# A change to a kernel

A Trainium2 kernel in Tile. Each change is traced through the code before it is run; then its result is given, and at the end why.

## The inputs

From the reference program:

~~~python
D_MODEL = 1024
BATCH = 1
SEQ = 512
DEPTH = 1
HEAD_DIM = 64
DIFF_HEADS = 4
DIFF_QK = 2 * HEAD_DIM
DIFF_V = 2 * HEAD_DIM
DIFF_WIDTH = DIFF_HEADS * DIFF_V
SWA_Q_HEADS = 8
SWA_KV_HEADS = 2
SWA_GROUP = SWA_Q_HEADS // SWA_KV_HEADS
SWA_WIDTH = SWA_Q_HEADS * HEAD_DIM
WINDOW = 128
BLOCK = 128
MIX_WIDTH = DIFF_WIDTH + SWA_WIDTH
N_ATT_HEADS = SWA_Q_HEADS + DIFF_HEADS
COL_DQ = DIFF_HEADS * DIFF_QK
COL_DK = DIFF_HEADS * DIFF_QK
COL_DV = DIFF_HEADS * DIFF_V
COL_SQ = SWA_Q_HEADS * HEAD_DIM
COL_SK = SWA_KV_HEADS * HEAD_DIM
COL_SV = SWA_KV_HEADS * HEAD_DIM
IN_WIDTH = COL_DQ + COL_DK + COL_DV + COL_SQ + COL_SK + COL_SV
SPLITS = (COL_DQ, COL_DQ + COL_DK, COL_DQ + COL_DK + COL_DV, COL_DQ + COL_DK + COL_DV + COL_SQ, COL_DQ + COL_DK + COL_DV + COL_SQ + COL_SK)
PEER_HEADS = 8
N_KEYS = 128
N_EXPERTS = N_KEYS * N_KEYS
PEER_QUERY = 256
PEER_HALF = PEER_QUERY // 2
PEER_TOPK = 16
PEER_CHUNK = 128
LN_EPS = 1e-5
DEEPNORM_ALPHA = (2 * DEPTH) ** 0.25
def setup_inputs(seed: int = 0) -> dict:
    key = jax.random.key(seed)
    ks = jax.random.split(key, 20)
    f32 = jnp.float32
    def nrm(k, shape, s):
        return jax.random.normal(k, shape, f32) * s
    col = jnp.arange(IN_WIDTH)
    is_v = ((col >= SPLITS[1]) & (col < SPLITS[2])) | (col >= SPLITS[4])
    col_scale = jnp.where(is_v, DEEPNORM_BETA, 1.0).astype(f32)
    L, D = DEPTH, D_MODEL
    return {
        "x": nrm(ks[0], (BATCH, SEQ, D), 1.0),
        "c": nrm(ks[1], (BATCH, D), 1.0),
        "w_ada": nrm(ks[2], (L, D, 6 * D), D ** -0.5),
        "b_ada": nrm(ks[3], (L, 6 * D), 0.01),
        "w_in": nrm(ks[4], (L, D, IN_WIDTH), D ** -0.5) * col_scale,
        "lambda_q1": nrm(ks[5], (L, HEAD_DIM), 0.1),
        "lambda_k1": nrm(ks[6], (L, HEAD_DIM), 0.1),
        "lambda_q2": nrm(ks[7], (L, HEAD_DIM), 0.1),
        "lambda_k2": nrm(ks[8], (L, HEAD_DIM), 0.1),
        "subln_g": 1.0 + nrm(ks[9], (L, DIFF_V), 0.02),
        "sinks": nrm(ks[10], (L, SWA_Q_HEADS), 0.5),
        "w_out": nrm(ks[11], (L, MIX_WIDTH, D), MIX_WIDTH ** -0.5 * DEEPNORM_BETA),
        "ln1_g": 1.0 + nrm(ks[12], (L, D), 0.02),
        "ln1_b": nrm(ks[13], (L, D), 0.02),
        "w_pq": nrm(ks[14], (L, D, PEER_HEADS * PEER_QUERY), D ** -0.5),
        "sub_keys": nrm(ks[15], (L, PEER_HEADS, 2, N_KEYS, PEER_HALF), PEER_HALF ** -0.5),
        "u_tab": nrm(ks[16], (L, N_EXPERTS, D), D ** -0.5 * DEEPNORM_BETA),
        "v_tab": nrm(ks[17], (L, N_EXPERTS, D), DEEPNORM_BETA),
        "ln2_g": 1.0 + nrm(ks[18], (L, D), 0.02),
        "ln2_b": nrm(ks[19], (L, D), 0.02),
    }
def setup_inputs(seed=0):
    import zlib
    import numpy as np
    out = dict(_drawn_inputs(seed))
    spreads = {}
    factors = {'b_ada': 4.283,
     'lambda_q1': 8.0,
     'lambda_k1': 3.389,
     'lambda_q2': 4.881,
     'lambda_k2': 6.329,
     'subln_g': 7.271,
     'sinks': 5.878,
     'ln2_g': 2.909,
     'ln2_b': 2.842}
    for name, (base, spread) in spreads.items():
        noise = np.random.default_rng([zlib.crc32(name.encode()), seed]).standard_normal(out[name].shape)
        drawn = base * np.exp(spread * noise) if base else spread * noise
        out[name] = __import__('jax').numpy.asarray(drawn.astype(out[name].dtype))
    for name, factor in factors.items():
        out[name] = (out[name] * factor).astype(out[name].dtype)
    return out
~~~

## The kernel

This version passes the check below.

~~~python
import math
from contextlib import ExitStack
import numpy as np
import concourse.bass as bass
import concourse.tile as tile
from concourse import mybir
from concourse.masks import make_identity
from concourse._compat import with_exitstack
F32 = mybir.dt.float32
F32R = mybir.dt.float32r
BF = mybir.dt.bfloat16
I32 = mybir.dt.int32
U32 = mybir.dt.uint32
AF = mybir.ActivationFunctionType
OP = mybir.AluOpType
AX = mybir.AxisListType
P = 128
D = 1024
S = 512
NT = S // P
KB = D // P
H = 8
K16 = 16
NKEY = 128
DT = NT - 1
TD = DT * P
TG = 16
NTG = TD // TG
EPS = 1e-5
ALPHA = 2.0 ** 0.25
LAM0 = 0.8 - 0.6 * math.exp(-0.0)
LOWEST = -3.0e38
NB = 32
GB = 8
@with_exitstack
def layer(ctx: ExitStack, tc: tile.TileContext, A, out, dbg=None):
    nc = tc.nc
    dma = nc.sync.dma_start
    dbg = dbg or {}
    const = ctx.enter_context(tc.tile_pool(name="const", bufs=1))
    stream = ctx.enter_context(tc.tile_pool(name="stream", bufs=1))
    hpool = ctx.enter_context(tc.tile_pool(name="hpool", bufs=1))
    dram = ctx.enter_context(tc.tile_pool(name="dram", bufs=1, space=bass.MemoryType.DRAM))
    ident = const.tile([P, P], F32, name="ident")
    make_identity(nc, ident)
    iota = const.tile([P, P], F32, name="iota")
    dma(iota, A["iota"].partition_broadcast(P))
    mhalf = const.tile([P, 1], F32, name="mhalf")
    nc.vector.memset(mhalf, -0.5)
    modc = const.tile([P, 48], F32, name="modc")
    bada = const.tile([P, 48], F32, name="bada")
    dma(bada, A["b_ada"])
    x1_d = [dram.tile([P, D], F32, name=f"x1_d{t}") for t in range(NT)]
    h2_d = dram.tile([P, D], F32, name="h2_d")
    g2_d = dram.tile([1, D], F32, name="g2_d")
    a_d = [dram.tile([P, TD], F32, name=f"a_d{e}") for e in range(NB)]
    g_d = dram.tile([NTG, P, NKEY, TG], F32, name="g_d")
    def split(src, shape, eng_hi=None):
        hi = stream.tile(shape, F32R, name="hi", tag="hi", bufs=3)
        lo = stream.tile(shape, F32R, name="lo", tag="lo", bufs=3)
        nc.scalar.copy(hi, src)
        split.last = nc.vector.tensor_sub(lo, src, hi.bitcast(F32))
        return hi, lo
    def load_raw(src, shape):
        raw = stream.tile(shape, F32, name="raw", tag="raw", bufs=3)
        dma(raw, src)
        return raw
    def mm3(ps, lh, ll, rh, rl, first, last):
        nc.tensor.matmul(ps, lh, rh, start=first, stop=False)
        nc.tensor.matmul(ps, lh, rl, start=False, stop=False)
        nc.tensor.matmul(ps, ll, rh, start=False, stop=last)
    def rsqrt_eps(pool, src, n, scale=1.0):
        v = pool.tile([P, n], F32, name="rs_v", tag="rs_v", bufs=4)
        nc.vector.tensor_scalar(v, src, scale, EPS, op0=OP.mult, op1=OP.add)
        r = pool.tile([P, n], F32, name="rs_r", tag="rs_r", bufs=4)
        nc.gpsimd.tensor_tensor(r, v, mhalf.to_broadcast([P, n]), op=OP.pow)
        return r
    def normalize(pool, pre):
        st = pool.tile([P, 2, 6], F32, name="ln_st", tag="ln_st", bufs=2)
        for i in range(2):
            nc.vector.bn_stats(st[:, i, :], pre[:, i * 512:(i + 1) * 512])
        mv = pool.tile([P, 2], F32, name="ln_mv", tag="ln_mv", bufs=2)
        nc.vector.bn_aggr(mv, st)
        r = rsqrt_eps(pool, mv[:, 1:2], 1)
        nc.vector.tensor_scalar(pre, pre, mv[:, 0:1], r, op0=OP.subtract, op1=OP.mult)
    hh = hpool.tile([P, KB, S], F32R, name="hh", tag="hh")
    hl = hpool.tile([P, KB, S], F32R, name="hl", tag="hl")
    pro = ExitStack()
    psA = pro.enter_context(tc.tile_pool(name="psA", bufs=8, space=bass.MemoryType.PSUM))
    def bank(shape=None):
        t = psA.tile([P, 512], F32, name="bank", tag="bank", bufs=8)
        return t
    def row_of(pool, cols, name):
        row = pool.tile([P, D], F32, name=name, tag=name)
        for g in range(2):
            ps = bank()
            for i in range(4):
                k = g * 4 + i
                nc.tensor.matmul(ps[:, i * P:(i + 1) * P], cols[:, k:k + 1].to_broadcast([P, P]), ident,
                                 start=True, stop=True)
            nc.scalar.copy(row[:, g * 512:(g + 1) * 512], ps)
        return row
    at_stack = ExitStack()
    mixp = at_stack.enter_context(tc.tile_pool(name="mixp", bufs=1, reuse_waits="tile"))
    mh = mixp.tile([P, KB, S], F32R, name="mh")
    ml = mixp.tile([P, KB, S], F32R, name="ml")
    gp_stack = ExitStack()
    at = gp_stack.enter_context(tc.tile_pool(name="at", bufs=1, reuse_waits="tile"))
    pg = gp_stack.enter_context(tc.tile_pool(name="pg", bufs=1, reuse_waits="tile"))
    csil = pg.tile([P, D], F32, name="csil")
    dma(csil, A["c"].partition_broadcast(P))
    nc.scalar.activation(csil, csil, AF.Silu)
    scale1 = const.tile([P, KB], F32, name="scale1")
    scale2 = const.tile([P, KB], F32, name="scale2")
    def gemv(which, b):
        n = which * KB + b
        c1 = slice(n, n + 1)
        w = pg.tile([P, D], F32, name="wada", tag="wada", bufs=3)
        dma(w, A["w_adaT"][n])
        junk = pg.tile([P, D], F32, name="junk", tag="junk", bufs=1)
        nc.vector.scalar_tensor_tensor(junk, w, 1.0, csil, op0=OP.mult, op1=OP.mult, accum_out=modc[:, c1])
        if which in (1, 4):
            sc = scale1 if which == 1 else scale2
            nc.vector.tensor_scalar(sc[:, b:b + 1], modc[:, c1], bada[:, c1], 1.0, op0=OP.add, op1=OP.add)
        else:
            nc.vector.tensor_add(modc[:, c1], modc[:, c1], bada[:, c1])
    def rest_mod():
        for w in (2, 4, 3, 5):
            for b in range(KB):
                gemv(w, b)
                yield
    def cols(which):
        return modc[:, which * KB:(which + 1) * KB]
    def drain(g, n=None):
        i = 0
        while n is None or i < n:
            try:
                next(g)
            except StopIteration:
                return False
            i += 1
        return True
    rest = rest_mod()
    dvn = at.tile([P, NT, 640], F32, name="dvn")
    def proj_T(src, pool, name, tag, bufs):
        hi, lo = split(load_raw(src, [P, KB, P]), [P, KB, P])
        ps = bank()
        for k in range(KB):
            mm3(ps, hi[:, k, :], lo[:, k, :], hh[:, k, :], hl[:, k, :], k == 0, k == KB - 1)
            if k % 2:
                yield
        t = pool.tile([P, S], F32, name=name, tag=tag, bufs=bufs)
        nc.scalar.copy(t, ps)
        return t
    pe_order = ExitStack()
    pe_order.enter_context(tc.manual_schedule(engines={mybir.EngineType.PE}))
    pv = [bank() for _ in range(NT)]
    pt4 = [bank() for _ in range(4)]
    for c in range(4):
        for j in range(2):
            k = 2 * c + j
            gemv(1, k)
            gemv(0, k)
            xt = pg.tile([P, S], F32, name="xt", tag="xt", bufs=2)
            dma(xt, A["xT"][:, k, :])
            if j == 0:
                dv_hl = split(load_raw(A["w_dv"][c], [P, 2, 512]), [P, 2, 512])
                t4_hl = split(load_raw(A["w_k4"][c], [P, 2, 512]), [P, 2, 512])
            nc.vector.tensor_scalar(xt, xt, scale1[:, k:k + 1], modc[:, k:k + 1], op0=OP.mult, op1=OP.add)
            nc.scalar.copy(hh[:, k, :], xt)
            nc.vector.tensor_sub(hl[:, k, :], xt, hh[:, k, :].bitcast(F32))
            for t in range(NT):
                ts_ = slice(t * P, (t + 1) * P)
                mm3(pv[t], hh[:, k, ts_], hl[:, k, ts_], dv_hl[0][:, j, :], dv_hl[1][:, j, :], k == 0, k == KB - 1)
            for t in range(4):
                ts_ = slice(t * P, (t + 1) * P)
                mm3(pt4[t], t4_hl[0][:, j, ts_], t4_hl[1][:, j, ts_], hh[:, k, :], hl[:, k, :], k == 0, k == KB - 1)
    qk4 = []
    for t in range(4):
        q = at.tile([P, S], F32, name="qk", tag="qk", bufs=6)
        nc.scalar.copy(q, pt4[t])
        qk4.append(q)
    for t in range(NT):
        nc.scalar.copy(dvn[:, t, 0:512], pv[t])
    subg = at.tile([P, P], F32, name="subg")
    dma(subg, A["subln_g"].partition_broadcast(P))
    nc.vector.tensor_scalar_mul(subg, subg, 1.0 - LAM0)
    sink = at.tile([P, 8], F32, name="sink")
    dma(sink, A["sinks"].partition_broadcast(P))
    lv = at.tile([P, 4, 64], F32, name="lv")
    dma(lv, A["lam"].partition_broadcast(P))
    lj = at.tile([P, 64], F32, name="lj")
    ls = at.tile([P, 2], F32, name="ls")
    for i in range(2):
        nc.vector.scalar_tensor_tensor(lj, lv[:, 2 * i, :], 1.0, lv[:, 2 * i + 1, :], op0=OP.mult, op1=OP.mult,
                                       accum_out=ls[:, i:i + 1])
    nc.scalar.activation(ls, ls, AF.Exp)
    nlam = at.tile([P, 1], F32, name="nlam")
    nc.vector.scalar_tensor_tensor(nlam, ls[:, 1:2], -LAM0, ls[:, 0:1], op0=OP.add, op1=OP.subtract)
    def to_mix_T(k, m):
        ps = bank()
        for t in range(NT):
            nc.tensor.transpose(ps[:, t * P:(t + 1) * P], m[:, t, :], ident)
        nc.scalar.copy(mh[:, k, :], ps)
        nc.vector.tensor_sub(ml[:, k, :], ps, mh[:, k, :].bitcast(F32))
    def small(name, shape):
        return at.tile(shape, F32, name=name, tag=name, bufs=3)
    def diff_a(h, dq, dk):
        bias = at.tile([P, S], F32, name="dbias", tag="dbias", bufs=2)
        dma(bias, A["dbias"][h])
        mx, nmx, z, rz = (small(n, [P, 8]) for n in ("mx", "nmx", "z", "rz"))
        cc = small("cc", [P, NT])
        av = at.tile([P, 10, P], F32, name="a", tag="a", bufs=2)
        for qb in (3, 2, 1, 0):
            nk = (qb + 1) * P
            sm = []
            hs = slice(2 * qb, 2 * qb + 2)
            for m in range(2):
                j = 2 * qb + m
                rows = slice(64 * m, 64 * m + 64)
                ps = bank()
                nc.tensor.matmul(ps[:, :nk], dq[rows, qb * P:nk], dk[rows, :nk], start=True, stop=True)
                s = at.tile([P, S], F32, name="s", tag="s", bufs=4)
                nc.vector.tensor_tensor_reduce(s[:, :nk], ps[:, :nk], bias[:, (3 - qb) * P:], op0=OP.add, op1=OP.max,
                                               scale=0.125, scalar=LOWEST, accum_out=mx[:, j:j + 1])
                sm.append(s)
            fill()
            nc.vector.tensor_scalar_mul(nmx[:, hs], mx[:, hs], -1.0)
            for m in range(2):
                j = 2 * qb + m
                nc.scalar.activation(sm[m][:, :nk], sm[m][:, :nk], AF.Exp, bias=nmx[:, j:j + 1],
                                     accum_out=z[:, j:j + 1])
            nc.vector.reciprocal(rz[:, hs], z[:, hs])
            nc.vector.scalar_tensor_tensor(cc[:, qb:qb + 1], z[:, 2 * qb:2 * qb + 1], rz[:, 2 * qb + 1:2 * qb + 2],
                                           nlam, op0=OP.mult, op1=OP.mult)
            o0 = qb * (qb + 1) // 2
            a = av[:, o0:o0 + qb + 1, :].rearrange("p k c -> p (k c)")
            nc.vector.scalar_tensor_tensor(a, sm[1][:, :nk], cc[:, qb:qb + 1], sm[0][:, :nk],
                                           op0=OP.mult, op1=OP.add)
        return av, rz
    def diff_av(h, po, qb, aT):
        for kb in range(qb + 1):
            nc.tensor.matmul(po[:, qb * P:(qb + 1) * P], aT[:, kb * P:(kb + 1) * P],
                             dvn[:, kb, h * P:(h + 1) * P], start=(kb == 0), stop=(kb == qb))
    def diff_b(h, st):
        av, rz = st
        pend = None
        ss = small("ss", [P, NT])
        o = at.tile([P, NT, P], F32, name="o", tag="o", bufs=2)
        po = bank()
        for qb in (3, 2, 1, 0):
            nk = (qb + 1) * P
            o0 = qb * (qb + 1) // 2
            pt = bank()
            for kb in range(qb + 1):
                nc.tensor.transpose(pt[:, kb * P:(kb + 1) * P], av[:, o0 + kb, :], ident)
            aT = at.tile([P, S], F32, name="aT", tag="aT", bufs=3)
            nc.scalar.copy(aT[:, :nk], pt[:, :nk])
            fill()
            if pend:
                diff_av(h, po, *pend)
            pend = (qb, aT)
        fill()
        diff_av(h, po, *pend)
        for qb in range(NT):
            oj = at.tile([P, P], F32, name="oj", tag="oj", bufs=1)
            nc.scalar.activation(o[:, qb, :], po[:, qb * P:(qb + 1) * P], AF.Copy, scale=rz[:, 2 * qb:2 * qb + 1])
            nc.scalar.activation(oj, o[:, qb, :], AF.Square, accum_out=ss[:, qb:qb + 1])
        r = rsqrt_eps(at, ss, NT, 1.0 / P)
        for qb in range(NT):
            nc.vector.scalar_tensor_tensor(o[:, qb, :], o[:, qb, :], r[:, qb:qb + 1], subg, op0=OP.mult, op1=OP.mult)
        return h, o
    def swa_a(j, sq, sk):
        bias = at.tile([P, 2, 256], F32, name="wbias", tag="wbias", bufs=2)
        for g in range(2):
            dma(bias[:, g, :], A["wbias"][j + 4 * g])
        mx, nmx, z, rz, es = (small(n, [P, NT, 2]) for n in ("mx", "nmx", "z", "rz", "es"))
        sk2 = sink[:, j:j + 5:4]
        av = at.tile([P, NT, 2, 256], F32, name="a", tag="a", bufs=2)
        for qb in range(NT):
            k0 = max(qb - 1, 0)
            nk = (qb + 1 - k0) * P
            s = av[:, qb]
            ps = bank()
            for g in range(2):
                rows = slice(64 * g, 64 * g + 64)
                pg_ = ps[:, g * 256:g * 256 + nk]
                nc.tensor.matmul(pg_, sq[rows, qb * P:(qb + 1) * P], sk[rows, k0 * P:(qb + 1) * P],
                                 start=True, stop=True)
                nc.vector.tensor_tensor_reduce(s[:, g, :nk], pg_, bias[:, g, 256 - nk:], op0=OP.add, op1=OP.max,
                                               scale=0.125, scalar=LOWEST, accum_out=mx[:, qb, g:g + 1])
            if qb % 2:
                fill()
            nc.vector.tensor_max(mx[:, qb, :], mx[:, qb, :], sk2)
            nc.vector.tensor_scalar_mul(nmx[:, qb, :], mx[:, qb, :], -1.0)
            for g in range(2):
                nc.scalar.activation(s[:, g, :nk], s[:, g, :nk], AF.Exp, bias=nmx[:, qb, g:g + 1],
                                     accum_out=z[:, qb, g:g + 1])
        nc.vector.tensor_add(es, nmx, sk2[:, None, :].to_broadcast([P, NT, 2]))
        nc.scalar.activation(es, es, AF.Exp)
        nc.vector.tensor_add(z, z, es)
        nc.vector.reciprocal(rz, z)
        return av, rz
    def swa_av(po, qb, aT):
        k0 = max(qb - 1, 0)
        nkb = qb + 1 - k0
        for g in range(2):
            for kb in range(nkb):
                c0 = qb * P + 64 * g
                nc.tensor.matmul(po[:, c0:c0 + 64], aT[:, g, kb * P:(kb + 1) * P],
                                 dvn[:, k0 + kb, 512 + 64 * g:576 + 64 * g], start=(kb == 0), stop=(kb == nkb - 1))
    def swa_b(j, st):
        av, rz = st
        pend = None
        o = at.tile([P, NT, P], F32, name="o", tag="o", bufs=2)
        po = bank()
        for qb in range(NT):
            k0 = max(qb - 1, 0)
            nkb = qb + 1 - k0
            nk = nkb * P
            pt = bank()
            for g in range(2):
                for kb in range(nkb):
                    nc.tensor.transpose(pt[:, g * 256 + kb * P:g * 256 + (kb + 1) * P],
                                        av[:, qb, g, kb * P:(kb + 1) * P], ident)
            aT = at.tile([P, 2, 256], F32, name="waT", tag="aT", bufs=3)
            nc.scalar.copy(aT[:, :, :nk], pt.rearrange("p (g c) -> p g c", g=2)[:, :, :nk])
            fill()
            if pend:
                swa_av(po, *pend)
            pend = (qb, aT)
        fill()
        swa_av(po, *pend)
        nc.vector.tensor_tensor(o.rearrange("p t (g e) -> p t g e", g=2),
                                po.rearrange("p (t g e) -> p t g e", t=NT, g=2),
                                rz[:, :, :, None].to_broadcast([P, NT, 2, 64]), op=OP.mult)
        return 4 + j, o
    proj = {0: (qk4[0], qk4[1]), 1: (qk4[2], qk4[3])}
    wo = []
    pw = {}
    def out_mm(t, ks):
        ts_ = slice(t * P, (t + 1) * P)
        if t not in pw:
            pw[t] = [bank() for _ in range(2)]
        for k in ks:
            for f in range(2):
                fs = slice(f * 512, (f + 1) * 512)
                mm3(pw[t][f], mh[:, k, ts_], ml[:, k, ts_], wo[k][0][:, fs], wo[k][1][:, fs], k == 0, k == KB - 1)
            yield
    def qk(b):
        return proj_T(A["w_inT"][b], at, "qk", "qk", 6)
    def filler():
        for u in (2, 3):
            q = yield from qk(u)
            k = yield from qk(4 + u)
            proj[u] = (q, k)
        svT = yield from proj_T(A["w_inT"][13], pg, "svT", "svT", 1)
        sk = yield from proj_T(A["w_inT"][12], at, "skp", "skp", 1)
        ps = bank()
        for t in range(NT):
            nc.tensor.transpose(ps[:, t * P:(t + 1) * P], svT[:, t * P:(t + 1) * P], ident)
        nc.scalar.copy(dvn[:, :, 512:640], ps.rearrange("p (t c) -> p t c", t=NT))
        for j in range(4):
            q = yield from qk(8 + j)
            proj[4 + j] = (q, sk)
    flow = filler()
    quota = [0.0, 0.0]
    def fill():
        quota[0] += quota[1]
        while quota[0] >= 1.0:
            quota[0] -= 1.0
            if not drain(flow, 1):
                return
    stage_a, stage_b = {}, {}
    per = (5, 5, 7, 10, 5, 4, 4, 0, 0, 0)
    for u in range(10):
        while u < 8 and u not in proj:
            drain(flow, 1)
        quota[1] = per[u] / (4.0 if u == 0 else 8.0)
        if u < 8:
            stage_a[u] = diff_a(u, *proj.pop(u)) if u < 4 else swa_a(u - 4, *proj.pop(u))
        if 0 <= u - 1 < 8:
            v = u - 1
            stage_b[v] = diff_b(v, stage_a.pop(v)) if v < 4 else swa_b(v - 4, stage_a.pop(v))
        if 0 <= u - 2:
            to_mix_T(*stage_b.pop(u - 2))
        if u > 0:
            drain(rest, 5)
    drain(flow)
    drain(rest)
    gp_stack.close()
    lt = at_stack.enter_context(tc.tile_pool(name="lt", bufs=1, reuse_waits="tile"))
    for k in range(KB):
        raw = load_raw(A["w_out"][k], [P, D])
        hi = lt.tile([P, D], F32R, name=f"wo_h{k}")
        lo = lt.tile([P, D], F32R, name=f"wo_l{k}")
        nc.scalar.copy(hi, raw)
        nc.vector.tensor_sub(lo, raw, hi.bitcast(F32))
        wo.append((hi, lo))
    ln1g = lt.tile([P, D], F32, name="ln1g")
    dma(ln1g, A["ln1_g"].partition_broadcast(P))
    ln1b = lt.tile([P, D], F32, name="ln1b")
    dma(ln1b, A["ln1_b"].partition_broadcast(P))
    lnc = lt.tile([P, 2, KB], F32, name="lnc")
    dma(lnc, A["ln1_c"])
    hs_c = lt.tile([P, 2, KB], F32, name="hs_c")
    nc.vector.tensor_mul(hs_c[:, 0], lnc[:, 0], scale2)
    nc.vector.tensor_mul(hs_c[:, 1], lnc[:, 1], scale2)
    nc.vector.tensor_add(hs_c[:, 1], hs_c[:, 1], cols(3))
    g1row = row_of(lt, cols(2), "g1row")
    h2h = hpool.tile([P, KB, S], F32R, name="h2h", tag="hh")
    h2l = hpool.tile([P, KB, S], F32R, name="h2l", tag="hl")
    def post_ln(t):
        pre = lt.tile([P, D], F32, name="pre", tag="pre", bufs=2)
        xt = lt.tile([P, D], F32, name="xin", tag="xin", bufs=2)
        dma(xt, A["x"][t])
        for i in range(2):
            s = slice(i * 512, (i + 1) * 512)
            nc.vector.tensor_mul(pre[:, s], pw[t][i], g1row[:, s])
        nc.vector.scalar_tensor_tensor(pre, xt, ALPHA, pre, op0=OP.mult, op1=OP.add)
        normalize(lt, pre)
        return pre, xt
    def post_T(t, pre):
        for g in range(2):
            ps = bank()
            for j in range(4):
                k = 4 * g + j
                nc.tensor.transpose(ps[:, j * P:(j + 1) * P], pre[:, k * P:(k + 1) * P], ident)
            hT = lt.tile([P, 4, P], F32, name="hT", tag="hT", bufs=2)
            for j in range(4):
                k = 4 * g + j
                nc.scalar.activation(hT[:, j, :], ps[:, j * P:(j + 1) * P], AF.Identity,
                                     bias=hs_c[:, 1, k:k + 1], scale=hs_c[:, 0, k:k + 1])
            d = (slice(None), slice(4 * g, 4 * g + 4), slice(t * P, (t + 1) * P))
            nc.scalar.copy(h2h[d], hT)
            nc.vector.tensor_sub(h2l[d], hT, h2h[d].bitcast(F32))
    def post_x(t, pre, x1):
        nc.vector.tensor_mul(x1, pre, ln1g)
        nc.vector.tensor_add(x1, x1, ln1b)
        dma(x1_d[t], x1)
        if "x1" in dbg:
            dma(dbg["x1"][t * P:(t + 1) * P, :], x1)
        if t == 0:
            sc2row = row_of(lt, scale2, "rowtmp")
            h2 = pre
            nc.vector.tensor_mul(h2, x1, sc2row)
            sh2row = row_of(lt, cols(3), "rowtmp")
            nc.vector.tensor_add(h2, h2, sh2row)
            dma(h2_d, h2)
            g2row = row_of(lt, cols(5), "rowtmp")
            dma(g2_d, g2row[0:1, :])
    ln = {}
    drain(out_mm(0, range(KB)))
    ln[0] = post_ln(0)
    drain(out_mm(1, range(KB)))
    post_T(0, ln[0][0])
    ln[1] = post_ln(1)
    post_x(0, *ln[0])
    drain(out_mm(2, range(KB)))
    post_T(1, ln[1][0])
    post_x(1, *ln[1])
    ln[2] = post_ln(2)
    drain(out_mm(3, range(KB)))
    post_T(2, ln[2][0])
    ln[3] = post_ln(3)
    post_T(3, ln[3][0])
    pe_order.close()
    post_x(2, *ln[2])
    post_x(3, *ln[3])
    at_stack.close()
    sel = ctx.enter_context(tc.tile_pool(name="sel", bufs=1, reuse_waits="tile"))
    vals = sel.tile([P, NT, 16, K16], F32, name="vals")
    idxs = sel.tile([P, NT, 16, K16], U32, name="idxs")
    lev = sel.tile([P, K16, K16], BF, name="lev")
    nc.vector.tensor_copy(lev, iota[:, 0:K16, None].to_broadcast([P, K16, K16]))
    def top16(src, v, ix):
        nc.vector.max(v[:, 0:8], src)
        nc.vector.max_index(ix[:, 0:8], v[:, 0:8], src)
        nc.vector.match_replace(src, v[:, 0:8], src, LOWEST)
        nc.vector.max(v[:, 8:16], src)
        nc.vector.max_index(ix[:, 8:16], v[:, 8:16], src)
    q_stack = ExitStack()
    pq = q_stack.enter_context(tc.tile_pool(name="pq", bufs=1, reuse_waits="tile"))
    skT = pq.tile([P, 16, NKEY], F32, name="skT")
    dma(skT, A["skT"])
    def scores(b, qT):
        ps = bank()
        for t in range(NT):
            nc.tensor.matmul(ps[:, t * P:(t + 1) * P], qT[:, t * P:(t + 1) * P], skT[:, b, :], start=True, stop=True)
        so = pq.tile([P, NT, NKEY], F32, name="so", tag="so", bufs=4)
        nc.scalar.copy(so.rearrange("p t n -> p (t n)"), ps)
        for t in (1, 2, 3, 0):
            top16(so[:, t, :], vals[:, t, b, :], idxs[:, t, b, :])
    prev = None
    for b in range(16):
        raw = load_raw(A["w_pqT"][b], [P, KB, P])
        hi, lo = split(raw, [P, KB, P])
        ps = bank()
        for k in range(KB):
            mm3(ps, hi[:, k, :], lo[:, k, :], h2h[:, k, :], h2l[:, k, :], k == 0, k == KB - 1)
        qT = pq.tile([P, S], F32, name="qT", tag="qT", bufs=3)
        nc.scalar.copy(qT, ps)
        if prev:
            scores(*prev)
        prev = (b, qT)
    scores(*prev)
    q_stack.close()
    pro.close()
    psB = ctx.enter_context(tc.tile_pool(name="psB", bufs=1, space=bass.MemoryType.PSUM, reuse_waits="tile"))
    ring = ctx.enter_context(tc.tile_pool(name="ring", bufs=1, reuse_waits="tile"))
    gath = ctx.enter_context(tc.tile_pool(name="gath", bufs=1, reuse_waits="tile"))
    acts = {}
    def accbank():
        return psB.tile([P, 512], F32, name="acc", tag="acc", bufs=6)
    def topk(t, pool):
        v4 = vals[:, t].rearrange("p (h two) k -> p h two k", two=2)
        ixb = sel.tile([P, H, 2, K16], BF, name="ixb", tag="ixb", bufs=1)
        nc.vector.tensor_copy(ixb, idxs[:, t].rearrange("p (h two) k -> p h two k", two=2))
        cand = sel.tile([P, H, 80], F32, name="cand", tag="cand", bufs=1)
        nc.vector.tensor_tensor(cand[:, :, 0:16], v4[:, :, 0, 0:1].to_broadcast([P, H, 16]), v4[:, :, 1, :], op=OP.add)
        nc.vector.tensor_tensor(cand[:, :, 16:72].rearrange("p h (a b) -> p h a b", b=8),
                                v4[:, :, 0, 1:8, None].to_broadcast([P, H, 7, 8]),
                                v4[:, :, 1, None, 0:8].to_broadcast([P, H, 7, 8]), op=OP.add)
        nc.vector.tensor_tensor(cand[:, :, 72:80], v4[:, :, 0, 8:16], v4[:, :, 1, 0:1].to_broadcast([P, H, 8]),
                                op=OP.add)
        yield 1.1
        tv = sel.tile([P, H, K16], F32, name="tv", tag="tv", bufs=1)
        tp = sel.tile([P, H, K16], U32, name="tp", tag="tp", bufs=1)
        for h in range(H):
            top16(cand[:, h, :], tv[:, h, :], tp[:, h, :])
            yield 0.75
        pf = sel.tile([P, H, K16], F32, name="pf", tag="pf", bufs=1)
        pu = sel.tile([P, H, K16], U32, name="pu", tag="pu", bufs=1)
        ex = sel.tile([P, H, K16], F32, name="ex", tag="ex", bufs=1)
        qf = sel.tile([P, H, K16], F32, name="qf", tag="qf", bufs=1)
        ab = sel.tile([P, 2, H, K16], BF, name="ab", tag="ab", bufs=1)
        nc.vector.tensor_copy(pf, tp)
        nc.vector.tensor_scalar(pu, pf, 8.0, 8.0, op0=OP.max, op1=OP.subtract)
        nc.vector.tensor_scalar(pu, pu, 3, None, op0=OP.logical_shift_right)
        nc.vector.tensor_copy(qf, pu)
        nc.vector.tensor_scalar(ex, pf, 72.0, 0.0, op0=OP.subtract, op1=OP.max)
        nc.vector.tensor_add(ab[:, 0], qf, ex)
        nc.vector.scalar_tensor_tensor(ex, qf, 8.0, ex, op0=OP.mult, op1=OP.add)
        nc.vector.tensor_scalar(qf, pf, 16.0, 8.0, op0=OP.is_ge, op1=OP.mult)
        nc.vector.tensor_sub(pf, pf, qf)
        nc.vector.tensor_sub(ab[:, 1], pf, ex)
        yield 1.8
        i01 = sel.tile([P, 2, H, K16], F32, name="i01", tag="i01", bufs=1)
        for s in range(2):
            ixx = pool.tile([P, H, K16, K16], BF, name="ixx", tag="ixx", bufs=1)
            nc.scalar.copy(ixx, ixb[:, :, s, :, None].to_broadcast([P, H, K16, K16]))
            eq = pool.tile([P, H, K16, K16], BF, name="eq", tag="eq", bufs=1)
            nc.vector.tensor_tensor(eq, ab[:, s, :, None, :].to_broadcast([P, H, K16, K16]),
                                    lev[:, None].to_broadcast([P, H, K16, K16]), op=OP.is_equal)
            yield 1.1
            nc.vector.tensor_mul(eq, eq, ixx)
            yield 1.1
            for w in (8, 4, 2):
                nc.vector.tensor_add(eq[:, :, 0:w, :], eq[:, :, 0:w, :], eq[:, :, w:2 * w, :])
            nc.vector.tensor_add(i01[:, s], eq[:, :, 0, :], eq[:, :, 1, :])
            yield 1.4
        g = sel.tile([P, H, K16], F32, name="g", tag="g", bufs=1)
        nc.vector.tensor_sub(g, tv, tv[:, :, 0:1].to_broadcast([P, H, K16]))
        nc.scalar.activation(g, g, AF.Exp)
        zg = sel.tile([P, H], F32, name="zg", tag="zg", bufs=1)
        nc.vector.tensor_reduce(zg, g, axis=AX.X, op=OP.add)
        nc.vector.reciprocal(zg, zg)
        nc.vector.tensor_mul(g, g, zg[:, :, None].to_broadcast([P, H, K16]))
        yield 1.0
        return i01, g
    def make_g(t, pool):
        i01, g = yield from topk(t, pool)
        ps = accbank()
        nc.tensor.transpose(ps[:, 0:P], i01[:, 0].rearrange("p h k -> p (h k)"), ident)
        nc.tensor.transpose(ps[:, P:2 * P], i01[:, 1].rearrange("p h k -> p (h k)"), ident)
        nc.tensor.transpose(ps[:, 2 * P:3 * P], g.rearrange("p h k -> p (h k)"), ident)
        iT = pool.tile([P, 3, P], F32, name="iT", tag="iT", bufs=1)
        nc.scalar.copy(iT.rearrange("p a t -> p (a t)"), ps[:, :3 * P])
        for tg in range(P // TG):
            stage = pool.tile([P, NKEY, TG], F32, name="stage", tag="stage", bufs=2)
            for q in range(TG // 8):
                t0 = tg * TG + q * 8
                oh0 = pool.tile([P, 8, P], F32, name="oh0", tag="oh0", bufs=1)
                nc.vector.tensor_tensor(oh0, iT[:, 0, t0:t0 + 8, None].to_broadcast([P, 8, P]),
                                        iota[:, None, :].to_broadcast([P, 8, P]), op=OP.is_equal)
                oh1 = pool.tile([P, 8, P], F32, name="oh1", tag="oh1", bufs=2)
                nc.vector.tensor_tensor(oh1, iT[:, 1, t0:t0 + 8, None].to_broadcast([P, 8, P]),
                                        iota[:, None, :].to_broadcast([P, 8, P]), op=OP.is_equal)
                go = pool.tile([P, 8, P], F32, name="go", tag="go", bufs=2)
                for i in range(8):
                    nc.scalar.activation(go[:, i, :], oh0[:, i, :], AF.Copy, scale=iT[:, 2, t0 + i:t0 + i + 1])
                for u in range(2):
                    ps = accbank()
                    for i in range(4):
                        nc.tensor.matmul(ps[:, i * P:(i + 1) * P], oh1[:, 4 * u + i, :], go[:, 4 * u + i, :],
                                         start=True, stop=True)
                    w = q * 8 + u * 4
                    nc.scalar.copy(stage[:, :, w:w + 4].rearrange("p i t -> p t i"),
                                   ps.rearrange("p (t i) -> p t i", t=4))
                yield 2.4
            dma(g_d[(t - 1) * (P // TG) + tg], stage)
    def all_g(pool):
        for t in range(1, NT):
            yield from make_g(t, pool)
    acc0 = gath.tile([P, D], F32, name="acc0")
    h2n = gath.tile([P, D], F32, name="h2n")
    dma(h2n, h2_d)
    def gather_tile(pool):
        i01, g = yield from topk(0, pool)
        ef = gath.tile([P, P], F32, name="ef")
        nc.vector.scalar_tensor_tensor(ef, i01[:, 0].rearrange("p h k -> p (h k)"), float(NKEY),
                                       i01[:, 1].rearrange("p h k -> p (h k)"), op0=OP.mult, op1=OP.add)
        ei = gath.tile([P, P], I32, name="ei")
        nc.vector.tensor_copy(ei, ef)
        w0 = gath.tile([P, P], F32, name="w0")
        nc.vector.tensor_copy(w0, g.rearrange("p h k -> p (h k)"))
        dots = gath.tile([P, P], F32, name="dots")
        yield 0.6
        def fetch(tab, j):
            b = gath.tile([P, D], F32, name="gb", tag="gb", bufs=4)
            nc.gpsimd.indirect_dma_start(out=b, out_offset=None, in_=A[tab],
                                         in_offset=bass.IndirectOffsetOnAxis(ap=ei[:, j:j + 1], axis=0))
            return b
        for j in range(P):
            b = fetch("u_tab", j)
            paced(nc.vector.scalar_tensor_tensor(b, b, 1.0, h2n, op0=OP.mult, op1=OP.mult,
                                                 accum_out=dots[:, j:j + 1]))
            yield 1.25
        nc.scalar.activation(dots, dots, AF.Gelu)
        nc.vector.tensor_mul(w0, w0, dots)
        for j in range(P):
            b = fetch("v_tab", j)
            if j == 0:
                paced(nc.vector.tensor_scalar_mul(acc0, b, w0[:, 0:1]))
            else:
                paced(nc.vector.scalar_tensor_tensor(acc0, b, w0[:, j:j + 1], acc0, op0=OP.mult, op1=OP.add))
            yield 1.2
    pace = []
    def paced(ins):
        if len(pace) > 1:
            tc.add_manual_dep(ins.ins, pace[-2].ins.name,
                              mybir.DependencyInfo(mybir.DependencyClass.NoSync, mybir.DependencyReason.DATA),
                              reason="spread over the blocks")
    def pull(gen, us):
        while us > 0:
            try:
                us -= next(gen)
            except StopIteration:
                return us
        return us
    def u_block(e):
        raw = load_raw(A["u_T"][e], [P, KB, P])
        hi, lo = split(raw, [P, KB, P])
        ps = psB.tile([P, TD], F32, name="st", tag="st", bufs=2)
        for k in range(KB):
            mm3(ps, hi[:, k, :], lo[:, k, :], h2h[:, k, P:], h2l[:, k, P:], k == 0, k == KB - 1)
        pace.append(split.last)
        a = ring.tile([P, TD], F32, name="a_r", tag="a_r", bufs=NB + 1)
        nc.scalar.activation(a, ps, AF.Gelu)
        acts[e] = a
    def keep(e):
        if NB <= e < 2 * NB:
            dma(a_d[e - NB], acts[e])
            acts[e] = None
    g_stack = ExitStack()
    gp = g_stack.enter_context(tc.tile_pool(name="gp", bufs=1, reuse_waits="tile"))
    gt = gather_tile(gp)
    gg = all_g(gp)
    c1 = c2 = 0.0
    for e in range(2 * NB):
        u_block(e)
        keep(e)
        if e < 8:
            drain(gt, 3 if e < 6 else 1)
            continue
        c1 = pull(gg, c1 + 3.4)
        c2 = pull(gt, c2 + 1.0)
    pull(gg, 1e9)
    g_stack.close()
    v_stack = ExitStack()
    vp = v_stack.enter_context(tc.tile_pool(name="vp", bufs=1, reuse_waits="tile"))
    pacc = [[accbank() for _ in range(2)] for _ in range(DT)]
    order = list(range(NB)) + list(range(2 * NB, NKEY)) + list(range(NB, 2 * NB))
    def g_load(e):
        gl = vp.tile([P, NTG, GB * TG], F32, name="gl", tag="gl", bufs=2)
        dma(gl, g_d.rearrange("g p i t -> p g (i t)")[:, :, e * TG:(e + GB) * TG])
        return gl
    def v_block(n):
        e = order[n]
        raw = load_raw(A["v_blk"][e], [P, D])
        hi, lo = split(raw, [P, D])
        a = acts.pop(e)
        if a is None:
            a = vp.tile([P, TD], F32, name="a_b", tag="a_b", bufs=2)
            dma(a, a_d[e - NB])
        w = vp.tile([P, TD], F32, name="w", tag="w", bufs=2)
        i = e % GB
        nc.vector.tensor_mul(w.rearrange("p (g t) -> p g t", t=TG), a.rearrange("p (g t) -> p g t", t=TG),
                             gl[:, :, i * TG:(i + 1) * TG])
        wh = vp.tile([P, TD], F32R, name="wh", tag="wh", bufs=3)
        wl = vp.tile([P, TD], F32R, name="wl", tag="wl", bufs=3)
        nc.scalar.copy(wh, w)
        pace.append(nc.vector.tensor_sub(wl, w, wh.bitcast(F32)))
        return n, hi, lo, wh, wl
    def v_mm(t, n, hi, lo, wh, wl):
        ts_ = slice(t * P, (t + 1) * P)
        for f in range(2):
            fs = slice(f * 512, (f + 1) * 512)
            mm3(pacc[t][f], wh[:, ts_], wl[:, ts_], hi[:, fs], lo[:, fs], n == 0, n == NKEY - 1)
    c2 = 0.0
    last = []
    LAST = 3
    for n in range(NKEY):
        if order[n] % GB == 0:
            gl = g_load(order[n])
        if n + 2 * NB < NKEY:
            u_block(n + 2 * NB)
            c2 = pull(gt, c2 + 3.2)
        else:
            c2 = pull(gt, c2 + 0.8)
        if n == NKEY - 12:
            pull(gt, 1e9)
            fa = hpool.tile([P, 4, D], F32, name="fa", tag="hh")
            fb = hpool.tile([P, 4, D], F32, name="fb", tag="hl")
            g2r, ln2g, ln2b = (fa[:, i, :] for i in range(3))
            dma(g2r, g2_d[0].partition_broadcast(P))
            dma(ln2g, A["ln2_g"].partition_broadcast(P))
            dma(ln2b, A["ln2_b"].partition_broadcast(P))
            xr = [fa[:, 3, :]] + [fb[:, i, :] for i in range(3)]
            for t in range(NT):
                dma(xr[t], x1_d[t])
            pre = [h2n] + [gath.tile([P, D], F32, name="gb", tag="gb", bufs=4) for _ in range(DT)]
            def finish(t, src):
                for f in range(2):
                    fs = slice(f * 512, (f + 1) * 512)
                    nc.vector.tensor_mul(pre[t][:, fs], src[f], g2r[:, fs])
                nc.vector.scalar_tensor_tensor(pre[t], xr[t], ALPHA, pre[t], op0=OP.mult, op1=OP.add)
                normalize(vp, pre[t])
                nc.vector.tensor_mul(pre[t], pre[t], ln2g)
                nc.vector.tensor_add(pre[t], pre[t], ln2b)
                dma(out[t], pre[t])
            finish(0, (acc0[:, 0:512], acc0[:, 512:1024]))
        blk = v_block(n)
        if n < NKEY - LAST:
            for t in range(DT):
                v_mm(t, *blk)
        else:
            last.append(blk)
    for t in range(DT):
        for blk in last:
            v_mm(t, *blk)
        finish(t + 1, pacc[t])
    v_stack.close()
def layout(inp):
    c = np.ascontiguousarray
    x = np.asarray(inp["x"])[0]
    w_in = np.asarray(inp["w_in"])[0]
    arr = {}
    arr["x"] = c(x.reshape(NT, P, D))
    arr["xT"] = c(x.T.reshape(KB, P, S).transpose(1, 0, 2))
    arr["c"] = c(np.asarray(inp["c"])[0])
    arr["w_adaT"] = c(np.asarray(inp["w_ada"])[0].T.reshape(48, P, D))
    arr["b_ada"] = c(np.asarray(inp["b_ada"])[0].reshape(48, P).T)
    def kblk(w):
        n = w.shape[1] // P
        return c(w.reshape(KB, P, n, P).transpose(2, 1, 0, 3))
    qk = [w_in[:, 0:1024]]
    sq = w_in[:, 1536:2048].reshape(D, 2, 4, 64)
    qk.append(sq.transpose(0, 2, 1, 3).reshape(D, 512))
    qk.append(w_in[:, 2048:2304])
    arr["w_inT"] = kblk(np.concatenate(qk, axis=1))
    arr["w_dv"] = c(w_in[:, 1024:1536].reshape(4, 2, P, 512).transpose(0, 2, 1, 3))
    k4 = np.concatenate([qk[0][:, o:o + P] for o in (0, 512, P, 512 + P)], axis=1)
    arr["w_k4"] = c(k4.reshape(4, 2, P, 512).transpose(0, 2, 1, 3))
    arr["lam"] = c(np.concatenate([np.asarray(inp[k])[0] for k in ("lambda_q1", "lambda_k1", "lambda_q2", "lambda_k2")]).reshape(4, 64))
    arr["subln_g"] = c(np.asarray(inp["subln_g"])[0])
    arr["sinks"] = c(np.asarray(inp["sinks"])[0])
    w_out = np.asarray(inp["w_out"])[0]
    swa = w_out[512:].reshape(2, 4, 64, D).transpose(1, 0, 2, 3).reshape(512, D)
    arr["w_out"] = c(np.concatenate([w_out[:512], swa]).reshape(KB, P, D))
    arr["ln1_c"] = c(np.stack([np.asarray(inp[k])[0].reshape(KB, P).T for k in ("ln1_g", "ln1_b")], axis=1))
    for k in ("ln1_g", "ln1_b", "ln2_g", "ln2_b"):
        arr[k] = c(np.asarray(inp[k])[0])
    arr["w_pqT"] = kblk(np.asarray(inp["w_pq"])[0])
    arr["skT"] = c(np.asarray(inp["sub_keys"])[0].reshape(16, NKEY, P).transpose(2, 0, 1))
    u = np.asarray(inp["u_tab"])[0]
    v = np.asarray(inp["v_tab"])[0]
    arr["u_tab"] = c(u)
    arr["v_tab"] = c(v)
    arr["u_T"] = c(u.reshape(NKEY, P, KB, P).transpose(0, 3, 2, 1))
    arr["v_blk"] = c(v.reshape(NKEY, P, D))
    arr["iota"] = np.arange(P, dtype=np.float32)
    slopes = np.exp2((-8.0 * np.arange(1, 13) / 12).astype(np.float32)).astype(np.float32)
    i = np.arange(P)[:, None]
    dist = (384 + i - np.arange(S)[None, :]).astype(np.float32)
    arr["dbias"] = np.stack([np.where(dist >= 0, -s * dist, np.float32(-1e30)) * np.float32(8) for s in slopes[8:]]).astype(np.float32)
    dist = (P + i - np.arange(2 * P)[None, :]).astype(np.float32)
    ok = (dist >= 0) & (dist < 128)
    arr["wbias"] = np.stack([np.where(ok, -s * dist, np.float32(-1e30)) * np.float32(8) for s in slopes[:8]]).astype(np.float32)
    return arr
def build(arrays, dbg_shapes=None):
    import concourse.bacc as _bacc
    nc = _bacc.Bacc("TRN2", target_bir_lowering=False, num_devices=1)
    A = {n: nc.dram_tensor(n, a.shape, mybir.dt.from_np(a.dtype), kind="ExternalInput").ap()
         for n, a in arrays.items()}
    out = nc.dram_tensor("out", (NT, P, D), F32, kind="ExternalOutput").ap()
    dbg = {n: nc.dram_tensor(n, s, F32, kind="ExternalOutput").ap() for n, s in (dbg_shapes or {}).items()}
    with tile.TileContext(nc) as tc:
        layer(tc, A, out, dbg)
    return nc
def kernel(**inputs):
    from concourse.bass_utils import run_bass_kernel_spmd as _run
    arrays = layout(inputs)
    nc = build(arrays)
    r = _run(nc, [arrays], core_ids=[0])
    return r.results[0]["out"].reshape(1, S, D)
~~~

## The check

Each version is built for the chip and then run in the instruction-level simulator with its race detector on. The run must end, and the outputs must be finite and agree with the reference within bounds. A version can fail by a data race, a semaphore race, a deadlock, NaN or inf, wrong values, a read of memory that it has not written, or a refusal by the build. The simulator fills memory that was never written with NaN and refuses most reads of bytes that still belong to an earlier tile. Tile gives a tile its slot at its first write; tiles of one tag take their slots in the order in which the code first writes them, while other ready work may be reordered; a deadlock over slots is found when the kernel is built. The race detector takes semaphore waits and drains, with what follows from them, as order. Queue order serves between TensorE's matmuls and transposes, except in the row-tile case below; on another engine it does not order a compute instruction's write after an earlier compute instruction's read, whatever the distance. It also counts as data races, when nothing orders them, two engines on one PSUM bank and 32-partition quadrant, reads included; two matmuls from different row tiles of one tiling mode into one bank and quadrant; and two Pool instructions in which different Q7 cores both read or both write the same 16 partitions, the cores being counted from each operand's start partition. A wait on an engine's compute instruction covers its earlier compute instructions. Most reads of SBUF or PSUM bytes last written under another tensor's name are refused, padding included.

## Change 1, to the kernel above

~~~diff
--- before.py
+++ after.py
@@ -55,6 +55,12 @@
     g2_d = dram.tile([1, D], F32, name="g2_d")
     a_d = [dram.tile([P, TD], F32, name=f"a_d{e}") for e in range(NB)]
     g_d = dram.tile([NTG, P, NKEY, TG], F32, name="g_d")
+    pace = [None]
+    def paced(ins):
+        if pace[0] is not None:
+            tc.add_manual_dep(ins.ins, pace[0].ins.name,
+                              mybir.DependencyInfo(mybir.DependencyClass.NoSync, mybir.DependencyReason.DATA),
+                              reason="spread over the blocks")
     def split(src, shape, eng_hi=None):
         hi = stream.tile(shape, F32R, name="hi", tag="hi", bufs=3)
         lo = stream.tile(shape, F32R, name="lo", tag="lo", bufs=3)
@@ -118,7 +124,7 @@
         w = pg.tile([P, D], F32, name="wada", tag="wada", bufs=3)
         dma(w, A["w_adaT"][n])
         junk = pg.tile([P, D], F32, name="junk", tag="junk", bufs=1)
-        nc.vector.scalar_tensor_tensor(junk, w, 1.0, csil, op0=OP.mult, op1=OP.mult, accum_out=modc[:, c1])
+        paced(nc.vector.scalar_tensor_tensor(junk, w, 1.0, csil, op0=OP.mult, op1=OP.mult, accum_out=modc[:, c1]))
         if which in (1, 4):
             sc = scale1 if which == 1 else scale2
             nc.vector.tensor_scalar(sc[:, b:b + 1], modc[:, c1], bada[:, c1], 1.0, op0=OP.add, op1=OP.add)
@@ -221,7 +227,7 @@
                 ps = bank()
                 nc.tensor.matmul(ps[:, :nk], dq[rows, qb * P:nk], dk[rows, :nk], start=True, stop=True)
                 s = at.tile([P, S], F32, name="s", tag="s", bufs=4)
-                nc.vector.tensor_tensor_reduce(s[:, :nk], ps[:, :nk], bias[:, (3 - qb) * P:], op0=OP.add, op1=OP.max,
+                pace[0] = nc.vector.tensor_tensor_reduce(s[:, :nk], ps[:, :nk], bias[:, (3 - qb) * P:], op0=OP.add, op1=OP.max,
                                                scale=0.125, scalar=LOWEST, accum_out=mx[:, j:j + 1])
                 sm.append(s)
             fill()
@@ -281,13 +287,15 @@
             k0 = max(qb - 1, 0)
             nk = (qb + 1 - k0) * P
             s = av[:, qb]
-            ps = bank()
+            pss = [bank() for _ in range(2)]
             for g in range(2):
                 rows = slice(64 * g, 64 * g + 64)
-                pg_ = ps[:, g * 256:g * 256 + nk]
+                pg_ = pss[g][:, :nk]
                 nc.tensor.matmul(pg_, sq[rows, qb * P:(qb + 1) * P], sk[rows, k0 * P:(qb + 1) * P],
                                  start=True, stop=True)
-                nc.vector.tensor_tensor_reduce(s[:, g, :nk], pg_, bias[:, g, 256 - nk:], op0=OP.add, op1=OP.max,
+            for g in range(2):
+                pg_ = pss[g][:, :nk]
+                pace[0] = nc.vector.tensor_tensor_reduce(s[:, g, :nk], pg_, bias[:, g, 256 - nk:], op0=OP.add, op1=OP.max,
                                                scale=0.125, scalar=LOWEST, accum_out=mx[:, qb, g:g + 1])
             if qb % 2:
                 fill()
@@ -384,8 +392,7 @@
             stage_b[v] = diff_b(v, stage_a.pop(v)) if v < 4 else swa_b(v - 4, stage_a.pop(v))
         if 0 <= u - 2:
             to_mix_T(*stage_b.pop(u - 2))
-        if u > 0:
-            drain(rest, 5)
+        drain(rest, 4)
     drain(flow)
     drain(rest)
     gp_stack.close()
@@ -510,6 +517,7 @@
     ring = ctx.enter_context(tc.tile_pool(name="ring", bufs=1, reuse_waits="tile"))
     gath = ctx.enter_context(tc.tile_pool(name="gath", bufs=1, reuse_waits="tile"))
     acts = {}
+    pace_next = [pace[0]]
     def accbank():
         return psB.tile([P, 512], F32, name="acc", tag="acc", bufs=6)
     def topk(t, pool):
@@ -635,12 +643,6 @@
             else:
                 paced(nc.vector.scalar_tensor_tensor(acc0, b, w0[:, j:j + 1], acc0, op0=OP.mult, op1=OP.add))
             yield 1.2
-    pace = []
-    def paced(ins):
-        if len(pace) > 1:
-            tc.add_manual_dep(ins.ins, pace[-2].ins.name,
-                              mybir.DependencyInfo(mybir.DependencyClass.NoSync, mybir.DependencyReason.DATA),
-                              reason="spread over the blocks")
     def pull(gen, us):
         while us > 0:
             try:
@@ -654,7 +656,7 @@
         ps = psB.tile([P, TD], F32, name="st", tag="st", bufs=2)
         for k in range(KB):
             mm3(ps, hi[:, k, :], lo[:, k, :], h2h[:, k, P:], h2l[:, k, P:], k == 0, k == KB - 1)
-        pace.append(split.last)
+        pace[0], pace_next[0] = pace_next[0], split.last
         a = ring.tile([P, TD], F32, name="a_r", tag="a_r", bufs=NB + 1)
         nc.scalar.activation(a, ps, AF.Gelu)
         acts[e] = a
@@ -700,7 +702,7 @@
         wh = vp.tile([P, TD], F32R, name="wh", tag="wh", bufs=3)
         wl = vp.tile([P, TD], F32R, name="wl", tag="wl", bufs=3)
         nc.scalar.copy(wh, w)
-        pace.append(nc.vector.tensor_sub(wl, w, wh.bitcast(F32)))
+        pace[0], pace_next[0] = pace_next[0], nc.vector.tensor_sub(wl, w, wh.bitcast(F32))
         return n, hi, lo, wh, wl
     def v_mm(t, n, hi, lo, wh, wl):
         ts_ = slice(t * P, (t + 1) * P)
~~~

### Trace

1. The diff, hunk by hunk.
- Hunk 1: `pace = [None]` and `paced` move to the top; the NoSync edge now goes to `pace[0]`.
- Hunk 2: the `scalar_tensor_tensor` of `gemv` is wrapped in `paced`; touches tags `wada`, `junk`, and `modc`.
- Hunk 3: `diff_a` records each `tensor_tensor_reduce` in `pace[0]`.
- Hunk 4: `swa_a` takes two tiles of tag `bank` per `qb`; both matmuls come first, then both reduces, each recorded in `pace[0]`.
- Hunk 5: `drain(rest, 4)` at every `u`, in place of 5 for `u > 0`.
- Hunk 6: `pace_next = [pace[0]]`.
- Hunk 7: the old `pace` list and `paced` go.
- Hunks 8 and 9: `u_block` and `v_block` shift `pace_next[0]` into `pace[0]`.

2. Are the handles valid? `paced` reads `ins.ins` and `pace[0].ins.name`. The returns of `scalar_tensor_tensor` and `tensor_sub` already serve this way in `gather_tile` and `u_block`. The return of `tensor_tensor_reduce` is a new use. The builder is not printed and the Trainium skill does not say what it returns. `split.last = nc.vector.tensor_sub(...)` shows that Vector builders hand back a handle with `.ins`; the risk stays open and small.

3. Direction of the edge. `pace[0]` always holds an instruction traced before the call, so the edge runs from an earlier Vector instruction to a later one, in the same call form as before. In the prologue the 16 calls `gemv(1, k)`, `gemv(0, k)` find `pace[0] is None` and get no edge. From `u = 0` on, each `gemv` follows the last reduce of stage a: `diff_a` with `qb = 0, m = 1` for u = 0..3, `swa_a` with `qb = 3, g = 1` for u = 4..7.

4. Can that edge close a cycle? The reduce needs a matmul, `bias`, a slot of `s` or `a` and a slot of `mx`. None of these waits on a later `gemv`: the `gemv` tiles are `wada` (3 slots) and `junk` (1), whose slots are freed by earlier `gemv`s only. The `wada` loads share the sync queue with the `raw`, `dbias` and `wbias` loads. At u = 0 four loads meet three slots, so the fourth waits for the first `gemv`, which waits for the reduce of `diff_a(0)`. That reduce needs `dbias[0]`, traced earlier and ready from the start. A load without a slot is not placed by the scheduler, and other ready work may pass it. Every edge follows trace order.

5. Count of `rest`. It yields 4 × 8 = 32 times. Four per trip over u = 0..7 gives 32: `which = 2` at u = 0, 1; 4 at u = 2, 3; 3 at u = 4, 5; 5 at u = 6, 7. At u = 8 `next` raises `StopIteration` and `drain` returns False. All columns of `modc` and `scale2` are written before `hs_c` and `row_of(lt, cols(2), ...)` read them, after `gp_stack.close()`. At u = 0 the inputs `csil` and `bada` are long written. No value changes.

6. New banks in `swa_a`: shapes. `qb = 0`: `k0 = 0`, `nk = 128`, output `pss[g][:, :128]`, keys `0:128`, bias `[:, g, 128:]`. `qb = 1`: `k0 = 0`, `nk = 256`, keys `0:256`. `qb = 3`: `k0 = 2`, keys `256:512`. Each output is at most 256 fp32 columns, inside one bank, with `start=True, stop=True`. The second loop reads exactly `pss[g][:, :nk]`, written by matmul `g` under the same tile. `rows` is not used in the second loop, so its stale value does nothing. One PSUM input per reduce.

7. Row tiles. Matmul `g = 0` reads partitions 0..63 and `g = 1` partitions 64..127, now back to back with no reduce between them. The Trainium skill, "PSUM — Partial Sum Buffer", states that two TensorE writes from different row tiles of one tiling mode into one bank and quadrant collide when nothing orders them. Here `pss = [bank() for _ in range(2)]` gives two tiles; `pss[0]` is still unread when `pss[1]` is written, or released by its reduce if the slot is reused. A reused slot is written only after the release of its former tile, which follows the Vector read by semaphore, and that read waited on the earlier matmul. No pair of row tiles meets unordered in a bank.

8. Bank pressure under `manual_schedule` for PE, 8 slots. Long-lived holders at u = 4..7:
- one `ps` of `proj_T` in the filler, open across `fill()`;
- `po` of `diff_b` or `swa_b`, whose matmuls end within the same trip; its readers need only `rz` of the previous stage;
- `pt` and the bank of `to_mix_T`, freed by Scalar and Vector copies right after their transposes.
During `swa_a`, only the filler bank needs later PE work to be freed. Eight `pss` tiles per call cycle through the other seven slots; each is freed by a reduce that needs its own matmul, `bias` and the slots of `av` and `mx`. The `pw` banks open only after the loop.

9. Slot of `av`, tag `a`, 2 slots. `av` of trip u needs the slot of trip u − 2, freed by the transposes of stage b at trip u − 1, which precede in PE order. With `g = 1` moved ahead of the first reduce, PE waits for nothing new except a second bank. First writes of tag `bank` stay in code order: `pss[0]`, `pss[1]`, then the filler. No wait on later PE work arises.

10. Pacing in the expert phase. At hunk 6 `pace[0]` and `pace_next[0]` both hold R, the last reduce of `swa_a(3)`. After `u_block(0)`: `pace[0] = R`, `pace_next = split0`. After `u_block(1)`: `pace[0] = split0`, equal to the old `pace[-2]`. After `u_block(e)`: split e − 1. In the v loop each shift matches one old `append`; the tuple is evaluated before assignment, so `tensor_sub` is emitted once and stored.

11. Can a paced instruction see R? For e = 0..5 `drain(gt, 3)` gives 18 steps, e = 6, 7 give 2 more. `topk` yields 1 + 8 + 1 + 6 + 1 = 17, and `yield 0.6` is the 18th. The first `paced` call falls at e = 6, with `pace[0] = split5`. The edges of this phase are the same as before, so no ordering is lost with the removed block, which held no semaphore wait.

12. Same-engine neighbours. The two reduces now adjoin on Vector, write `s[:, 0]`, `s[:, 1]` and separate columns of `mx`; `tensor_max` reads both, as a tracked read after write. `junk` is rewritten by each `gemv` through its single slot, ordered by release. SBUF use is unchanged; PSUM stays at 8 slots.

13. Weighing. No fault follows from the printed lines. The riskiest new access is the back-to-back pair of row-tile matmuls, closed by `pss = [bank() for _ in range(2)]`. The open risks are the handle of `tensor_tensor_reduce` (step 2) and a slot deadlock at build, for which steps 4, 8 and 9 find no cycle. The version is expected to pass.

Verdict before the run: it passes the check (chance of passing: 82 in 100).

### Result

The version passed the check.

## Why change 1 passed

A near version failed with a data race:

~~~text
PsumBankConflict: PSUM bank conflict (core 0): PE WRITE(bank_1309) and the earlier PE WRITE(bank_1309) both use PSUM bank 0, partitions 0-31, and nothing orders them: the earlier instruction is PE instruction #471 and engine PE is only synchronized with PE instructions through #457. PSUM collision: two Tensor Engine matmuls from different row tiles (stationary operands at SBUF partitions 0 and 64, tiling mode 64x128) write the same PSUM bank quadrant (partitions 0-127 and 0-127) without ordering. The PE array runs different row tiles of one tiling mode concurrently; on trn2 this is NRT error 1004 (PSUM_COLLISION) at 4 or more fp32 columns per matmul and silently wrong sums at 1-2 columns.
[cut]
~~~

From that version to this one:

~~~diff
--- before.py
+++ after.py
@@ -288,12 +288,12 @@
             nk = (qb + 1 - k0) * P
             s = av[:, qb]
-            ps = bank()
+            pss = [bank() for _ in range(2)]
             for g in range(2):
                 rows = slice(64 * g, 64 * g + 64)
-                pg_ = ps[:, g * 256:g * 256 + nk]
+                pg_ = pss[g][:, :nk]
                 nc.tensor.matmul(pg_, sq[rows, qb * P:(qb + 1) * P], sk[rows, k0 * P:(qb + 1) * P],
                                  start=True, stop=True)
             for g in range(2):
-                pg_ = ps[:, g * 256:g * 256 + nk]
+                pg_ = pss[g][:, :nk]
                 pace[0] = nc.vector.tensor_tensor_reduce(s[:, g, :nk], pg_, bias[:, g, 256 - nk:], op0=OP.add, op1=OP.max,
                                                scale=0.125, scalar=LOWEST, accum_out=mx[:, qb, g:g + 1])
~~~

The riskiest place is `swa_a`. The change issues both score matmuls first and both reduces afterwards. With `rows = slice(64 * g, 64 * g + 64)`, matmul `g = 0` takes its operands from partitions 0..63 and `g = 1` from 64..127: two row tiles, each writing all 128 output partitions, back to back on PE. The Trainium skill, "PSUM — Partial Sum Buffer", states that different row tiles may not write one bank and quadrant at the same time, disjoint halves of the bank being no protection that it names; the message states the same rule.

The line that holds is `pss = [bank() for _ in range(2)]`, with `pg_ = pss[g][:, :nk]`: each row tile has its own tile and so its own bank.

The near version kept `ps = bank()` and `ps[:, g * 256:g * 256 + nk]`. Its message names two PE writes of one tile, `bank_1309`, with stationary operands at partitions 0 and 64, which fits this pair and these differing lines.

The original kernel also shares one bank there. It was protected by the `tensor_tensor_reduce` of `g = 0` standing between the matmuls: the Vector read waits for the first matmul, and the second matmul likely waits for that same-bank read. Behaviour on a chip: not run.

The trace in hindsight. Step 7 decided it, by the right cause; the near version's message confirms that hazard.

Step 9 holds, but is loose in one clause: "first writes of tag `bank` stay in code order: `pss[0]`, `pss[1]`, then the filler". `swa_a` calls `fill()` only under `if qb % 2`, and the filler's open `ps` may have been first written earlier; the order is code order, not that fixed sequence. Step 8 says that the readers of `po` need only `rz`; they also need a slot of tag `o` (2 slots), which the transposes of `to_mix_T` free one trip earlier, so its conclusion stands. The counts of steps 5 (32) and 11 (17, 18, `split5`) recount correctly.

Step 2 rested on the unprinted builder, and step 4 on a guess about how the scheduler places a load without a slot. The pass settles both for the build and simulator: the handle of `tensor_tensor_reduce` is valid and no slot deadlock arose.

To carry over. When a change removes or moves the instruction that stood between two matmuls whose operands start at different partitions (0 and 64), check that their outputs are separate PSUM tiles; different columns of one bank do not keep row tiles apart.
